# A change to a kernel

A Trainium2 kernel in raw Bass. Each change is traced through the code before it is run; then its result is given, and at the end why.

## The inputs

From the reference program:

~~~python
D_MODEL = 1024
BATCH = 1
SEQ = 256
DEPTH = 2
N_MIXERS = 4
D_FF = 2816
EPS = 1e-6
S5_GROUP = 16
S5_GROUPS = D_MODEL // S5_GROUP
S5_STATE = 64
DT_MIN = 1e-3
DT_MAX = 1e-1
CONV_W = 31
GM_CHUNK = 128
GM_E = 2 * D_MODEL
GM_HEADS = 8
HEAD_DIM = 64
AT_HEADS = D_MODEL // HEAD_DIM
PATTERNS = ((128, 1), (512, 4), (2048, 16))
N_PATTERNS = len(PATTERNS)
BLOCK = 128
NUM_BUCKETS = 32
MAX_DISTANCE = 2048
N_A_LAYERS = DEPTH // 2
N_B_LAYERS = DEPTH - N_A_LAYERS
ALPHA = (2.0 * DEPTH) ** 0.25
BETA = (8.0 * DEPTH) ** -0.25
LN_EPS = 1e-5
NEG_INF = -1e30
RET_HEADS = 4
RET_QK_DIM = D_MODEL // RET_HEADS
RET_V_DIM = 2 * D_MODEL // RET_HEADS
RET_CHUNK = 128
RET_IN = 2 * RET_HEADS * RET_QK_DIM + 2 * RET_HEADS * RET_V_DIM
NSA_HEADS = 16
NSA_GROUPS = 4
NSA_REP = NSA_HEADS // NSA_GROUPS
NSA_HEAD_DIM = D_MODEL // NSA_HEADS
N_BRANCH = 3
CMP_STRIDE = 16
CMP_LEN = 2 * CMP_STRIDE
CMP_HIDDEN = 256
SLC_BLOCK = 64
SLC_TOPK = 16
WINDOW = 512
Q_BLOCK = 128
PEER_HEADS = 8
def setup_inputs(seed=0):
    out = dict(first_inputs(seed))
    for name, value in second_inputs(seed + 1).items():
        if name != "x":
            out[name + "_2"] = value
    return out
def setup_inputs(seed=0):
    import zlib
    import numpy as np
    out = dict(_drawn_inputs(seed))
    spreads = {}
    factors = {'s5_a_re': 200.0,
     's5_b_glu': 8.0,
     'cv_b_in': 6.198,
     'cv_dw_b': 3.854,
     'cv_ln_b': 6.541,
     'cv_b_out': 4.499,
     'ada_b_2': 3.247,
     'kv_ada_b_2': 29.218,
     'cmp_pe_2': 8.0,
     'cmp_b1_2': 64.0,
     's5_a_im': 15.884,
     's5_log_dt': 15.933,
     's5_b_re': 23.762,
     's5_b_im': 24.406,
     's5_c_re': 23.658,
     's5_c_im': 24.693}
    for name, (base, spread) in spreads.items():
        noise = np.random.default_rng([zlib.crc32(name.encode()), seed]).standard_normal(out[name].shape)
        drawn = base * np.exp(spread * noise) if base else spread * noise
        out[name] = jnp.asarray(drawn.astype(out[name].dtype))
    for name, factor in factors.items():
        out[name] = (out[name] * factor).astype(out[name].dtype)
    return out
~~~

## The kernel

This version passes the check below. Parts that the changes do not touch are left out, as marked.

~~~python
from contextlib import ExitStack, contextmanager
import numpy as np
import concourse.bass as bass
from concourse import mybir
ALU = mybir.AluOpType
ACT = mybir.ActivationFunctionType
AX = mybir.AxisListType
F32 = mybir.dt.float32
F32R = mybir.dt.float32r
U32 = mybir.dt.uint32
I32 = mybir.dt.int32
P = 128
# ... lines 13 to 56 left out
    _at += _n
NCOLS = _at
ROWS = {}
for _i, _name in enumerate(["post00", "post01", "post02", "post10", "post11", "post12", "cv_b_out"]
                           + [f"ln_{a}{l}{j}" for l in range(2) for j in range(2) for a in "gb"]):
    ROWS[_name] = _i
class Kernel:
    pass
class Ring:
    def __init__(self, k, total):
        self.k, self.total = k, total
        self.landed = [k.nc.alloc_semaphore(f"landed{j}") for j in range(RING)]
        self.hi_done = k.nc.alloc_semaphore("hi_done")
        self.lo_done = k.nc.alloc_semaphore("lo_done")
        self.used = k.nc.alloc_semaphore("used")
        self.early = k.nc.alloc_semaphore("early")
        self.issued = self.next = self.n_early = self.split_to = 0
    def take(self, n):
        first = self.next
        self.next += n
        return first
    def part(self, n, half, lo):
        return self.k.parts[:, (2 * n + half) % HALVES, lo, :]
    def raw(self, n, half):
        return self.k.ring[:, n % RING, half * HALF:(half + 1) * HALF]
    def wait_split(self, pe, n, half, i=0):
        pe.wait_ge(self.lo_done, 2 * n + half + 1 + 2 * RING * i)
    def wait_used(self, eng, n, more=0):
        eng.wait_ge(self.used, 2 * n + 2 + 2 * more)
    def split_hi(self, act, n, i=0):
        act.wait_ge(self.landed[n % RING], 16 * (n // RING + 1) + 16 * i)
        for half in range(2):
            if not known(i) or n >= 2:
                act.wait_ge(self.used, 2 * n + half - HALVES + 1 + 2 * RING * i)
            act.activation(self.part(n, half, 0), self.raw(n, half), ACT.Copy).then_inc(self.hi_done, 1)
    def split_lo(self, v, n, i=0):
        for half in range(2):
            v.wait_ge(self.hi_done, 2 * n + half + 1 + 2 * RING * i)
            v.tensor_tensor(self.part(n, half, 1), self.raw(n, half), self.part(n, half, 0).bitcast(F32),
                            ALU.subtract).then_inc(self.lo_done, 1)
    def lo_parts(self, eng, first, begin, end):
        if begin:
            eng.wait_ge(self.lo_done, 2 * (first + begin))
        def tile(f, j, i):
            self.split_lo(eng, first + begin + j, i)
        rounds(eng, end - begin, RING, tile)
    def stream(self, sp, early=(), late=()):
        for dst, src in early:
            sp.dma_start(dst, src).then_inc(self.early, 16)
            self.n_early += 16
        end = min(self.total, self.next + RING)
        n = self.issued
        def load(n, i=0):
            if not known(i) or n >= RING:
                sp.wait_ge(self.lo_done, 2 * (n - RING) + 2 + 2 * RING * i)
            sp.dma_start(self.k.ring[:, n % RING, :], self.k.dram["wts"][n + i * RING]).then_inc(self.landed[n % RING], 16)
        while n < end and n < RING:
            load(n)
            n += 1
        turns = (end - n - (2 * RING if late else 0)) // RING
        if turns > 1:
            with sp.Fori(0, turns) as i:
                for j in range(RING):
                    load(n + j, i)
            n += turns * RING
        for dst, src in late:
            sp.dma_start(dst, src).then_inc(self.early, 16)
            self.n_early += 16
        while n < end:
            load(n)
            n += 1
        self.issued = end
        if early or late:
            sp.wait_ge(self.early, self.n_early)
    def split_before(self, first):
        return max(0, self.split_to - first)
@contextmanager
def stage(k, names):
    nc = k.nc
    k.stages += 1
# ... lines 137 to 144 stand in the diff
    def done(self, ins):
        ins.then_inc(self.sem, 1)
        self.n += 1
    def wait(self):
        self.eng.wait_ge(self.sem, self.n)
    def link(self, ins):
        self.done(ins)
        self.wait()
def known(v):
    return isinstance(v, int)
def rounds(eng, n, unroll, body):
    full = n // unroll
    for j in range(min(unroll, n)):
        body(j, j, 0)
    if full > 2:
        with eng.Fori(1, full) as i:
            for j in range(unroll):
                body(i * unroll + j, j, i)
        first = full * unroll
    else:
        first = unroll
    for f in range(first, n):
        body(f, f % unroll, f // unroll)
def col(k, name, i):
    at = COLS[name]
    return k.cols[:, at + i:at + i + 1] if known(i) else k.cols[:, bass.ds(i + at, 1)]
def bc(ap, shape):
    return ap.broadcast_to(shape)
def rows_to_columns(k, src):
    with stage(k, "turned hi") as (s, block):
        @block.sync
        def _(sp):
            k.w.stream(sp)
        @block.tensor
        def _(pe):
            for c2 in range(KC // 2):
                for c in (2 * c2, 2 * c2 + 1):
                    for tt in range(TT):
                        at = (c % 2) * T + tt * P
                        last = pe.transpose(k.ps[:, 4 + c2, at:at + P], src[:, tt, c * P:(c + 1) * P], k.ident[:, :])
                last.then_inc(s["turned"], 1)
        two = lambda ap: ap.rearrange("p (c t) -> p c t", c=2)
        @block.scalar
        def _(act):
            for c2 in range(KC // 2):
                act.wait_ge(s["turned"], c2 + 1)
                act.activation(k.hT[:, 0, 2 * c2:2 * c2 + 2, :], two(k.ps[:, 4 + c2, :]), ACT.Copy).then_inc(s["hi"], 1)
        @block.vector
        def _(v):
            for c2 in range(KC // 2):
                v.wait_ge(s["hi"], c2 + 1)
                v.tensor_tensor(k.hT[:, 1, 2 * c2:2 * c2 + 2, :], two(k.ps[:, 4 + c2, :]),
                                k.hT[:, 0, 2 * c2:2 * c2 + 2, :].bitcast(F32), ALU.subtract)
def split_columns(k, src, n=KC):
    with stage(k, "hi") as (s, block):
        dst = [part(k, p, n, src.shape[2]) for p in range(2)]
        @block.sync
        def _(sp):
            k.w.stream(sp)
        @block.scalar
        def _(act):
            for h in range(2):
                c = slice(h * n // 2, (h + 1) * n // 2)
                act.activation(dst[0][:, c], src[:, c], ACT.Copy).then_inc(s["hi"], 1)
        @block.vector
        def _(v):
            for h in range(2):
                c = slice(h * n // 2, (h + 1) * n // 2)
                v.wait_ge(s["hi"], h + 1)
                v.tensor_tensor(dst[1][:, c], src[:, c], dst[0][:, c].bitcast(F32), ALU.subtract)
def part(k, lo, n, m):
    return k.hT[:, lo, :, :].rearrange("p c t -> p (c t)")[:, 0:n * m].rearrange("p (c t) -> p c t", c=n)
def products(pe, out, a, b, start, stop):
    for x, y in ((0, 0), (0, 1), (1, 0)):
        last = pe.matmul(out, a(x), b(y), start=start and x + y == 0, stop=stop and x == 1)
    return last
def residual_ln(k, gate, ln_g, ln_b, out):
    with stage(k, "g_in b_in moments rooted finished out_done dve") as (s, block):
        rows = out.rearrange("(a p) n -> p a n", p=P)
        aggr = lambda tt: k.stat[:, 24 + 2 * tt:26 + 2 * tt]
# ... lines 225 to 228 left out
        def _(sp):
            sp.dma_start(k.row[:, 0, :], k.dram["rows"][ROWS[ln_g]]).then_inc(s["g_in"], 16)
            sp.dma_start(k.row[:, 1, :], k.dram["rows"][ROWS[ln_b]]).then_inc(s["b_in"], 16)
            for n, (tt, cols) in enumerate(pieces):
                sp.wait_ge(s["finished"], n + 1)
                sp.dma_start(rows[:, tt, cols], k.x[:, tt, cols]).then_inc(s["out_done"], 16)
            sp.wait_ge(s["out_done"], 16 * len(pieces))
        @block.scalar
        def _(act):
            load_root_table(k, act)
            for tt in range(TT):
                act.wait_ge(s["moments"], tt + 1)
                act.activation(root(tt), aggr(tt)[:, 1:2], ACT.Sqrt, bias=k.eps[:, 2:3]).then_inc(s["rooted"], 1)
# ... lines 242 to 281 left out
class Entry:
    sems = "e_biased e_gained e_squared e_rooted e_updated e_normed e_turned e_hi e_lo e_dve"
# ... lines 284 to 360 left out
        def _(pe):
            warm(k, pe, first, WARM if post else 0)
            for tt in range(TT):
                pe.wait_ge(s["e_normed"], tt + 1)
                for kc in range(KC):
                    last = pe.transpose(turned(kc)[:, tt * P:(tt + 1) * P], k.tmp[:, tt, kc * P:(kc + 1) * P], k.ident[:, :])
                    if tt == TT - 1 and of_bank(kc) == kc + 1:
                        last.then_inc(s["e_turned"], 1)
def ln_row(k, n):
    return k.big[:, 28672 + 1024 * n:29696 + 1024 * n]
def ln_loads(k, gate, which=None):
# ... lines 372 to 375 left out
class ModEntry:
    sems = "e_gained e_squared e_rooted e_updated e_inverse e_normed e_turned e_value e_odd e_hi e_lo e_dve e_rows"
# ... lines 378 to 380 left out
        at = kc // 2 % 2 * T
# ... lines 382 to 476 left out
        def _(pe):
            warm(k, pe, first, WARM_LN if ln else WARM)
            for tt in range(TT):
                if ln:
                    pe.wait_ge(s["e_normed"], tt + 1)
                    if tt:
                        pe.wait_ge(s["e_squared"], 2)
                else:
                    pe.wait_ge(s["e_updated"], tt + 1)
                    pe.wait_ge(s["e_rooted"], 2)
                for kc in range(KC):
                    last = pe.transpose(self.turned(kc)[:, tt * P:(tt + 1) * P], k.x[:, tt, kc * P:(kc + 1) * P], k.ident[:, :])
                    if tt == TT - 1 and kc % 4 == 3:
                        last.then_inc(s["e_turned"], 1)
# ... lines 491 to 501 left out
class SplitEntry:
    sems = "e_sum e_func e_hi e_lo"
# ... lines 504 to 525 left out
        def _(v):
            def add(kc):
                v.tensor_tensor(src[:, kc, :], src[:, kc, :], other[:, kc, :], ALU.add).then_inc(s["e_sum"], 1)
            if other is not None:
                add(0)
                add(1)
            if done < 1:
                k.w.split_lo(v, first)
            for kc in range(KC):
                if other is not None and kc + 2 < KC:
                    add(kc + 2)
                v.wait_ge(s["e_hi"], kc + 1)
                v.tensor_tensor(k.hT[:, 1, kc, :], src[:, kc, :], k.hT[:, 0, kc, :].bitcast(F32), ALU.subtract).then_inc(s["e_lo"], 1)
# ... lines 539 to 542 left out
def splitting(k, block, first, n, after=None, act_first=None, entry=None, ahead=0, beside=None):
# ... lines 544 to 549 left out
    def _(act):
        if act_first:
            act_first(act)
        for f in range(n):
            if after and f >= 2:
                after(act, f - 2)
            if f >= done_hi:
                k.w.split_hi(act, first + f)
        if ahead:
            k.w.split_hi(act, first + n)
        if after:
            for f in range(max(n - 2, 0), n):
                after(act, f)
        if ahead:
            load_root_table(k, act)
# ... lines 565 to 612 left out
def project_columns(k, n, evacuate, early=(), entry=None, ahead=0, finish=None):
    first = k.w.take(n)
    with stage(k, "stored " + (entry.sems if entry else "")) as (s, block):
# ... lines 616 to 618 left out
        def _(sp):
            k.w.stream(sp, early)
        @block.tensor
        def _(pe):
            def tile(f, j, i):
                if not known(f) or f >= 4:
                    pe.wait_ge(s["stored"], f - 3)
                column_product(k, pe, first + j, k.ps[:, 4 + j % 4, 0:T], i,
                               s["e_lo"] if entry and known(f) and f == 0 else None)
            rounds(pe, n, RING, tile)
# ... lines 629 to 638 left out
        splitting(k, block, first, n, after, entry=entry, ahead=ahead, beside=beside)
def project_rows(k, groups=1, evacuate=None, start=True, stop=True, ahead=0, late=(), entry=None, beside=None):
    n = KC * groups
    first = k.w.take(n)
    with stage(k, "stored beside " + (entry.sems if entry else "")) as (s, block):
# ... lines 644 to 646 left out
        def _(sp):
            k.w.stream(sp, (), late)
        @block.tensor
        def _(pe):
            for f in range(n):
                g, kc = f // KC, f % KC
                if g >= 2 and kc == 0:
                    pe.wait_ge(s["stored"], 4 * (g - 1))
                if entry:
                    pe.wait_ge(s["e_lo"], f + 1)
                row_product(k, pe, first + f, lambda tt, half: k.ps[:, 4 * (g % 2) + 2 * tt + half, :],
                            lambda lo, tt: k.hT[:, lo, kc, tt * P:(tt + 1) * P],
                            start and kc == 0, stop and kc == KC - 1)
# ... lines 660 to 666 left out
        splitting(k, block, first, n, after if evacuate else None, ahead=ahead, entry=entry,
                  beside=beside and (lambda v, f: beside(v, s["beside"], f)))
class ModAccumulation:
    sems = "mod_bias mod_used mod_landed0 mod_landed1 mod_landed2 mod_landed3"
# ... lines 671 to 675 left out
        at = MOD_AT + D * (m % MOD_BUFS)
# ... lines 677 to 713 left out
class ModSums:
# ... lines 715 to 719 left out
    def sums(self, pe, begin=0, end=None):
        k, n_rows = self.k, len(self.rows)
        end = n_rows if end is None else end
        for n in range(begin, end):
# ... lines 724 to 769 left out
class HeldUps:
# ... lines 771 to 782 left out
    def scalar(self, act, begin, end):
        for f in range(begin, end):
# ... lines 785 to 789 left out
    def lo_parts(self, eng, begin, end):
        self.k.w.lo_parts(eng, self.first, begin, end)
# ... lines 792 to 795 left out
        def _(sp):
            k.w.stream(sp)
        @block.tensor
        def _(pe):
            def item(f, j, i):
                pe.wait_ge(s["gated"], f + 1)
                row_product(k, pe, first + j, lambda tt, half: k.ps[:, 2 * tt + half, :],
                            lambda lo, tt: k.gatedT[:, j % 2, lo, tt * P:(tt + 1) * P], known(f) and f == 0, False, i)
            rounds(pe, items, RING, item)
        @block.scalar
        def _(act):
            def item(f, j, i):
                k.w.split_hi(act, first + j, i)
            rounds(act, items, RING, item)
        @block.vector
        def _(v):
            def item(f, j, i):
                k.w.split_lo(v, first + j, i)
            rounds(v, items, RING, item)
        @block.gpsimd
        def _(pool):
            def item(f, j):
                if f >= 2:
                    k.w.wait_used(pool, first + f - 2)
                a = src(f)
                pool.tensor_tensor(k.gatedT[:, j % 2, 0, :], a, bc(k.iota[:, 0:1], [P, T]), ALU.subtract).then_inc(s["gated_hi"], 1)
                pool.wait_ge(s["gated_hi"], f + 1)
                pool.tensor_tensor(k.gatedT[:, j % 2, 1, :], a, k.gatedT[:, j % 2, 0, :].bitcast(F32),
                                   ALU.subtract).then_inc(s["gated"], 1)
            for f in range(items):
                item(f, f % 2)
def gated_mlp(k, items, ups, func, factor, early=(), start=True, beside=None, entry=None, ahead=0, late=()):
# ... lines 828 to 836 left out
    names = ["activated multiplied gated_hi gated" + (" low_out summed" if paired else "")] + [x.sems for x in (beside, entry) if x]
# ... lines 838 to 841 left out
        def _(sp):
            k.w.stream(sp, early, late)
# ... lines 844 to 928 left out
        def _(v):
            def add(f, j):
                v.wait_ge(s["low_out"], f + 1)
                v.tensor_tensor(k.acted[:, j % 2, :], k.acted[:, j % 2, :], k.ps[:, 4 + j % 4, 0:T], ALU.add).then_inc(s["summed"], 1)
            def item(f, j):
                v.wait_ge(s["activated"], f + 1)
                v.tensor_tensor(k.acted[:, j % 2, :], k.acted[:, j % 2, :], factor(f, j % 4), ALU.mult).then_inc(s["multiplied"], 1)
            if beside:
                splits_beside(v, k.w.split_lo, item, beside.vector, done)
            else:
                splits(v, k.w.split_lo, add if paired else item, done, item if paired else None)
            if ahead:
                k.w.split_lo(v, first + n_tiles)
        @block.gpsimd
        def _(pool):
            def item(f, j, i):
                pool.wait_ge(s["multiplied"], f + 1)
                if not known(f) or f >= 2:
                    k.w.wait_used(pool, steady + per - 1 - 2 * per, f * per)
                pool.tensor_tensor(k.gatedT[:, j % 2, 0, :], k.acted[:, j % 2, :], bc(k.iota[:, 0:1], [P, T]),
                                   ALU.subtract).then_inc(s["gated_hi"], 1)
                pool.wait_ge(s["gated_hi"], f + 1)
                pool.tensor_tensor(k.gatedT[:, j % 2, 1, :], k.acted[:, j % 2, :], k.gatedT[:, j % 2, 0, :].bitcast(F32),
                                   ALU.subtract).then_inc(s["gated"], 1)
            if beside:
                beside.gpsimd(pool, s)
            rounds(pool, items, BODY, item)
# ... lines 956 to 982 left out
class ScanTables:
    sems = "bc_in dt_exp mag_exp red sines zeroed table summed placed"
    def __init__(self, k):
        big = k.big
        self.k, self.par, self.at = k, s5_par(k), ScanLayout(k)
# ... lines 988 to 1029 left out
        for dst, at, h in self.places[b]:
# ... lines 1031 to 1040 left out
        k, par, at = self.k, self.par, self.at
# ... lines 1042 to 1162 left out
def s5(k):
    at = ScanLayout(k)
# ... lines 1165 to 1168 left out
    with stage(k, "stored g_turned g_act g_dve moved " + entry.sems) as (s, block):
# ... lines 1170 to 1172 left out
        def _(sp):
            k.w.stream(sp)
        @block.tensor
        def _(pe):
            for f in range(KC):
                if f >= 4:
                    pe.wait_ge(s["stored"], f - 3)
                column_product(k, pe, first + f, k.ps[:, 4 + f % 4, 0:T], 0, s["e_lo"] if f == 0 else None)
            for n, (part, g) in enumerate(batches):
                if n >= 4:
                    pe.wait_ge(s["g_dve" if n % 2 else "g_act"], n // 2 - 1)
                for m in range(4):
                    last = pe.transpose(k.ps[:, n % 4, m * P:(m + 1) * P], turned[part][:, 4 * g + m, :], k.ident[:, :])
                last.then_inc(s["g_turned"], 1)
            warm(k, pe, first, 18)
# ... lines 1188 to 1193 left out
        splitting(k, block, first, KC, after, entry=entry)
        to = chunks.rearrange("p (c j) q -> p c j q", j=4)
# ... lines 1196 to 1198 left out
        def _(act):
            act.wait_ge(s["stored"], KC)
            for n in range(0, 16, 2):
                act.wait_ge(s["g_turned"], n + 1)
                act.activation(*put(n), ACT.Copy).then_inc(s["g_act"], 1)
                act.activation(*moves(KC - 2)[n], ACT.Copy)
        @block.vector
        def _(v):
            v.wait_ge(s["stored"], KC)
            for n in range(1, 16, 2):
                v.wait_ge(s["g_turned"], n + 1)
                v.tensor_copy(*put(n)).then_inc(s["g_dve"], 1)
                v.tensor_copy(*moves(KC - 2)[n])
        @block.gpsimd
        def _(pool):
            st = Steps(pool, s["moved"])
            for h in range(2):
                st.link(pool.tensor_tensor(at.skip[h].rearrange("p (s h) -> p s h", h=32), bc(cols_of("eye4", 32).unsqueeze(1), [P, 16, 32]),
                                   bc(cols_of("s5_d4", ST)[:, 16 * h:16 * h + 16].unsqueeze(2), [P, 16, 32]), ALU.mult))
            st.link(pool.memset(at.mult, 0.0))
            for c in range(0, KC - 2, 2):
                pool.wait_ge(s["stored"], c + 2)
                for move in moves(c):
                    st.link(pool.tensor_copy(*move))
# ... lines 1223 to 1225 left out
        def _(sp):
            k.w.stream(sp)
# ... lines 1228 to 1373 left out
def conv(k, mods):
# ... lines 1375 to 1397 left out
    with stage(k, names + Entry.sems + " " + MOD_SEMS) as (s, block):
# ... lines 1399 to 1402 left out
        def _(sp):
            k.w.stream(sp)
            mod.stored(sp)
# ... lines 1406 to 1602 left out
def retention_core(k, mods, qk, val, gate, dec):
# ... lines 1604 to 1621 left out
    with stage(k, names) as (s, block):
        mod = ModSums(k, mods, k.tmp[0:MOD_ROWS, 0, :], 0, (N_PEER1,), s)
        @block.sync
        def _(sp):
            k.w.stream(sp, (), ln_loads(k, 2, "00"))
            mod.stored(sp)
# ... lines 1628 to 1682 left out
        def _(act):
# ... lines 1684 to 1697 left out
            def weights(begin, end):
                for f in range(max(begin, done), end):
# ... lines 1700 to 1716 left out
        def _(pool):
            for f in range(done, 2):
                k.w.split_lo(pool, first + f)
            mod.gpsimd(pool)
            for f in range(2, n_tiles + 1):
                k.w.split_lo(pool, first + f)
# ... lines 1723 to 1759 left out
def peer(k, layer, norm, late, ahead):
# ... lines 1761 to 1786 left out
    with stage(k, "scored stored dve maxed exped picked turned " + HELD_SEMS) as (s, block):
        beside = HeldUps(k, HELD, func, W[:, PK - HELD:, :], 6, s)
        @block.sync
        def _(sp):
            k.w.stream(sp)
        @block.gpsimd
        def _(pool):
            beside.lo_parts(pool, 0, HELD_POOL)
# ... lines 1795 to 1811 left out
        def _(act):
            for n in range(8):
                if n == 4:
                    beside.scalar(act, 0, 1)
                act.wait_ge(s["scored"], n + 1)
                act.activation(sc_[:, n // 4, 4 * (n % 4):4 * (n % 4) + 4, :].rearrange("p c n -> p (c n)"),
                               k.ps[:, n % 4, :], ACT.Copy).then_inc(s["stored"], 1)
            beside.scalar(act, 1, HELD_EXP)
            act.wait_ge(s["maxed"], 1)
            act.activation(cv, cv, ACT.Exp).then_inc(s["exped"], 1)
            beside.scalar(act, HELD_EXP, HELD)
        @block.vector
        def _(v):
# ... lines 1825 to 1863 left out
            def select(side, op, keys_, values):
                for tt in range(TT):
# ... lines 1866 to 1868 left out
                    st.link(v.tensor_tensor(eq, eq, bc(values(tt).unsqueeze(2), [P, PH, PTOP, PTOP]), ALU.mult))
# ... lines 1870 to 1901 left out
        def _(sp):
            k.w.stream(sp)
# ... lines 1904 to 1929 left out
        def _(pool):
            def group(g, j, i):
                b = j % 2
                if not known(g) or g >= 2:
                    pool.wait_ge(s["scattered"], g - 1)
                second(pool, g, b, ON_GPSIMD).then_inc(s["second_p"], 1)
            for g in range(groups):
                group(g, g % 4, 0)
        @block.tensor
        def _(pe):
            def group(g, j, i):
                b = j % 2
                pe.wait_ge(s["second_v"], g + 1)
                pe.wait_ge(s["second_p"], g + 1)
                pe.wait_ge(s["second_a"], g + 1)
                if not known(g) or g >= 4:
                    pe.wait_ge(s["weighted"], g - 3)
                for q in range(4):
                    last = pe.matmul(k.ps[:, j, q * P:(q + 1) * P], one2[:, b, q, :], one1[:, b, q, :],
                                     start=True, stop=True)
                last.then_inc(s["scattered"], 1)
            rounds(pe, groups, 4, group)
# ... lines 1952 to 1997 left out
        def _(sp):
            k.w.stream(sp)
        @block.tensor
        def _(pe):
            for kc in range(KC):
                n, half = first + kc // 2, kc % 2
                k.w.wait_split(pe, n, half)
                for tt in range(TT):
                    last = products(pe, k.ps[:, tt, :], lambda lo: k.hT[:, lo, kc, tt * P:(tt + 1) * P],
                                    lambda lo: k.w.part(n, half, lo), kc == 0, kc == KC - 1)
                last.then_inc(k.w.used, 1)
# ... lines 2009 to 2013 left out
        splitting(k, block, first, 4, after, ahead=1)
        @block.vector
        def _(v):
            for c in range(2):
                for m in range(16):
                    v.tensor_scalar(blk[:, c, m, :].rearrange("p (g n) -> p g n", g=NG),
                                    kvs[:, 4 * c:4 * c + 4, 2 * m:2 * m + CS * (NCMP - 1) + 1:CS],
                                    col(k, "cmp_pe", 16 * c + m), None, ALU.add).then_inc(s["blocked"], 1)
# ... lines 2022 to 2028 left out
        def _(sp):
            sp.dma_start(w2k, k.dram["cmp_w2k"]).then_inc(s["w2_in"], 16)
            sp.dma_start(w2v, k.dram["cmp_w2v"]).then_inc(s["w2_in"], 16)
            k.w.stream(sp)
# ... lines 2033 to 2100 left out
def nsa(k):
# ... lines 2102 to 2131 left out
    names = "doubled cleared c_scored c_maxed c_exped c_picked c_turned c_kept c_dve gated scored dve minned exped scaled weighed turned back summed stored"
    with stage(k, names) as (s, block):
        @block.sync
        def _(sp):
            k.w.stream(sp)
        @block.tensor
        def _(pe):
# ... lines 2139 to 2166 left out
            def values(p):
# ... lines 2168 to 2205 left out
            for i in range(n_items + 3):
# ... lines 2207 to 2213 left out
                if i >= 4 and i % 2 == 0:
                    values((i - 4) // 2)
        @block.vector
        def _(v):
# ... lines 2218 to 2243 left out
            def keep(n, qt):
                v.wait_ge(s["c_turned"], n + 1)
                v.wait_ge(s["cleared"], TT)
# ... lines 2247 to 2252 left out
                m, o = i % HEADS_BUFS, (i - 1) % HEADS_BUFS
                if new:
                    qt, h = items[i]
                    nk = wide(qt)
                    block_ = two(score_bank(i), qt)[:, :, nk - P:nk]
                    v.wait_ge(s["scored"], i + 1)
                    st.done(v.tensor_tensor(block_, block_, bc(mask[:, T - P:T].unsqueeze(1), [P, 2, P]), ALU.add))
                if old:
                    v.wait_ge(s["exped"], 2 * i)
                    st.done(v.reciprocal(small[:, o, 6:8], small[:, o, 4:6]))
                st.wait()
                if new:
                    st.done(v.tensor_reduce(small[:, m, 0:2], two(score_bank(i), qt), AX.X, ALU.max))
                if old:
                    before = items[i - 1]
                    v.tensor_tensor(small[:, o, 8:10], small[:, o, 6:8], gate(before[0])[:, 1:3, before[1]],
                                    ALU.mult).then_inc(s["scaled"], 1)
                if new:
                    st.wait()
                    v.tensor_scalar(small[:, m, 2:4], small[:, m, 0:2], -1.0, None, ALU.mult).then_inc(s["minned"], 1)
                if i < TT:
                    keep(i, 1 - i)
        @block.gpsimd
        def _(pool):
            for qt in range(TT):
                pool.memset(csT[qt], 0.0).then_inc(s["cleared"], 1)
            blocks = lambda ap: ap.rearrange("p (g n) -> p g n", n=HD)
            for tt in range(TT):
                pool.tensor_copy(val2[:, tt].rearrange("p g (e n) -> p g e n", e=2),
                                 bc(blocks(k.val[:, tt, :]).unsqueeze(2), [P, 2 * NG, 2, HD])).then_inc(s["doubled"], 1)
            pool.tensor_copy(vc2.rearrange("p g (e n) -> p g e n", e=2),
                             bc(blocks(k.vc).unsqueeze(2), [P, NG, 2, HD])).then_inc(s["doubled"], 1)
            for i in range(n_items):
                qt, h = items[i]
                m = i % HEADS_BUFS
                pool.wait_ge(s["scaled"], i + 1)
                pool.tensor_tensor(two(pr[:, m], qt), two(pr[:, m], qt),
                                   bc(small[:, m, 8:10].unsqueeze(2), [P, 2, wide(qt)]), ALU.mult).then_inc(s["weighed"], 1)
            k.w.split_lo(pool, first + 1)
        @block.scalar
        def _(act):
            for n in range(split, 1):
                k.w.split_hi(act, first)
            for n, qt in enumerate((1, 0)):
                act.wait_ge(s["c_maxed"], n + 1)
                act.activation(cs[qt][:, :, 0:NCMP], cs[qt][:, :, 0:NCMP], ACT.Exp).then_inc(s["c_exped"], 1)
            k.w.wait_used(act, first)
            for tt in range(TT):
                act.activation(gates[:, tt, :], k.ps[:, tt, 0:48], ACT.Sigmoid).then_inc(s["gated"], 1)
            for i in range(n_items + 5):
                if i < n_items:
                    qt, h = items[i]
                    nk, m = wide(qt), i % HEADS_BUFS
                    act.wait_ge(s["minned"], i + 1)
                    if i >= HEADS_BUFS:
                        act.wait_ge(s["turned"], i - HEADS_BUFS + 1)
                    for b in range(2):
                        act.activation(pr[:, m, b * nk:(b + 1) * nk], score_bank(i)[:, b * nk:(b + 1) * nk], ACT.Exp,
                                       bias=small[:, m, 2 + b:3 + b], accum_out=small[:, m, 4 + b:5 + b]).then_inc(s["exped"], 1)
                j = i - 2
                if 0 <= j < n_items:
                    qt, h = items[j]
                    act.wait_ge(s["turned"], j + 1)
                    if j >= HEADS_BUFS:
                        act.wait_ge(s["summed"], (j - HEADS_BUFS) // 2 + 1)
                    act.activation(prT[:, j % HEADS_BUFS, 0:2 * wide(qt)], k.ps[:, 6 + j % 2, 0:2 * wide(qt)],
                                   ACT.Copy).then_inc(s["back"], 1)
                j = i - 5
                if j >= 0 and j % 2 == 0 and j + 1 < n_items:
                    qt, h = items[j]
                    act.wait_ge(s["summed"], j // 2 + 1)
                    for e in range(2):
                        last = act.activation(oT[rows(e), h // 2, queries(qt)], k.ps[rows(e), (j // 2) % 2, e * P:(e + 1) * P],
                                              ACT.Copy)
                    last.then_inc(s["stored"], 1)
            k.w.split_hi(act, first + 1)
    project_rows(k, ahead=1, late=ln_loads(k, 10, "10"), entry=SplitEntry(k, oT))
def build(nc, dram, out, total):
    with ExitStack() as ctx:
        def sb(name, shape, dt=F32):
# ... lines 2333 to 2338 stand in the diff
        k.parts = sb("parts", [P, HALVES, 2, HALF], F32R)
        k.tmp = sb("tmp", [P, TT, D])
        k.big_t = sb("big", [P, PK * T])
        k.big = k.big_t[:, :]
        k.ident = sb("ident", [P, P])
        k.iota = sb("iota", [P, P])
        k.acted = sb("acted", [P, 2, T])
        k.gatedT = sb("gatedT", [P, 2, 2, T], F32R)
        k.pickT = sb("pickT", [P, 3, T])
        k.cols = sb("cols", [P, NCOLS])
        k.stat = sb("stat", [P, 42])
        k.c_act = sb("c_act", [P, KC])
        k.select = sb("select", [P, 2 * MOD_ROWS - 1])
        k.eps = sb("eps", [P, 3])
        k.mod_cols = sb("mod_cols", [P, 14 * KC])
        k.gain = sb("gain", [P, len(NORMS), 2, KC])
        k.ps = ctx.enter_context(nc.psum_tensor("ps", [P, 8, 512], F32))
        k.row = k.big[:, 24576:26624].rearrange("p (a n) -> p a n", a=2)
        k.w = Ring(k, total)
        k.mod_rows = nc.dram_tensor("mod_rows", (14, D), F32).ap()
        k.kT = k.big[:, 16384:18432].rearrange("p (c t) -> p c t", c=8)
        k.val = k.big[:, 15360:16384].rearrange("p (c n) -> p c n", c=TT)
        k.kcT = k.big[:, 15104:15164]
        k.vc = k.big[:, 14848:15104]
        with stage(k, "in_ par_in") as (s, block):
            @block.scalar
            def _(act):
                par = s5_par(k)
                for n in (A_RE, A_IM, DT):
                    act.dma_start(par[:, n, :], dram["s5_par"][n]).then_inc(s["par_in"], 16)
                act.wait_ge(s["in_"], 64)
                act.activation(k.c_act[:, :], k.cols[:, COLS["c"]:COLS["c"] + KC], ACT.Silu)
                act.wait_ge(s["par_in"], 48)
            @block.vector
            def _(v):
                v.memset(k.select[:, 0:MOD_ROWS - 1], 0.0)
                v.memset(k.select[:, MOD_ROWS - 1:MOD_ROWS], 1.0)
                v.memset(k.select[:, MOD_ROWS:], 0.0)
                for m in (*ScanLayout(k).cx, ScanLayout(k).turned[0]):
                    v.memset(m, 0.0)
                v.memset(k.eps[:, 0:1], EPS)
                v.memset(k.eps[:, 1:2], 4 * EPS)
                v.memset(k.eps[:, 2:3], LN_EPS)
            @block.gpsimd
            def _(pool):
                pool.memset(ScanLayout(k).turned[1], 0.0)
                pool.memset(ScanLayout(k).outof[0][:, 0:ST // 2, :], 0.0)
            @block.sync
            def _(sp):
                sp.dma_start(k.x[:, :, :], k.dram["x_in"].rearrange("(a p) n -> p a n", p=P)).then_inc(s["in_"], 16)
                sp.dma_start(k.cols[:, :], k.dram["cols_in"]).then_inc(s["in_"], 16)
                sp.dma_start(k.ident[:, :], k.dram["ident_in"]).then_inc(s["in_"], 16)
                sp.dma_start(k.iota[:, :], k.dram["iota_in"]).then_inc(s["in_"], 16)
                k.w.stream(sp)
                sp.wait_ge(s["in_"], 64)
        mods = [ModAccumulation(k, *rows) for rows in (MOD_FFN01, MOD_FFN10, MOD_FFN11)]
        steps = [
            lambda: ffn(k, 0, 0, Entry(k, 0), beside=ScanTables(k)), lambda: s5(k),
            lambda: ffn(k, 0, 1, Entry(k, 2, True), beside=mods[0]),
            lambda: ffn(k, 1, 0, Entry(k, 3, True, 0.5), beside=mods[1]), lambda: conv(k, mods[:2]),
            lambda: ffn(k, 1, 1, Entry(k, 5, True, bias=True), beside=mods[2]),
            lambda: retention(k, mods[2:]), lambda: peer(k, 0, N_PEER0, ln_loads(k, 5, "01"), 1),
            lambda: (shared_kv(k), nsa(k)), lambda: peer(k, 1, N_PEER1, ln_loads(k, 13), 0),
            lambda: residual_ln(k, ln_row(k, 0), "ln_g11", "ln_b11", out),
        ]
        for step in steps:
            step()
def column_tiles(w):
    n = w.shape[1] // P
    return w.reshape(KC, P, n, P).transpose(2, 1, 0, 3).reshape(n, P, TILE)
def row_tiles(w):
    nk, g = w.shape[0] // P, w.shape[1] // TILE
    return w.reshape(nk, P, g, TILE).transpose(2, 0, 1, 3).reshape(g * nk, P, TILE)
def weave(ups, downs):
    out = [u[f] for f in range(2) for u in ups]
    for g in range(len(downs) - 2):
        out += [u[g + 2] for u in ups] + [downs[g]]
    return out + [downs[-2], downs[-1]]
def lay_out(a):
    tiles = []
# ... lines 2419 to 2517 left out
~~~

## The check

Each version is built for the chip and then run in the instruction-level simulator with its race detector on. The run must end, and the outputs must be finite and agree with the reference within bounds. A version can fail by a data race, a semaphore race, a deadlock, NaN or inf, wrong values, a read of memory that it has not written, or a refusal by the build. The simulator fills memory that was never written with NaN and refuses most reads of bytes that still belong to an earlier tile.

## Change 1, to the kernel above

~~~diff
--- before.py
+++ after.py
@@ -137,8 +137,15 @@
     sems = {n: nc.alloc_semaphore(f"{n}_{k.stages}") for n in names.split()}
     with nc.Block(no_gpsimd_drain=True) as block:
         yield sems, block
-    nc.clear_and_free_semaphores(list(sems.values()))
-    nc.all_engine_barrier()
+    numbers = sorted(x.num for x in sems.values())
+    begin = 0
+    for at in range(1, len(numbers) + 1):
+        if at == len(numbers) or numbers[at] != numbers[at - 1] + 1:
+            nc.gpsimd.sem_clear(range(numbers[begin], numbers[at - 1] + 1))
+            begin = at
+    for x in k.cleared:
+        nc.release_semaphore(x)
+    k.cleared = list(sems.values())
 class Steps:
     def __init__(self, eng, sem):
         self.eng, self.sem, self.n = eng, sem, 0
@@ -2333,6 +2340,7 @@
             return ctx.enter_context(nc.sbuf_tensor(name, shape, dt))
         k = Kernel()
         k.nc, k.stages, k.dram = nc, 0, dram
+        k.cleared = []
         k.ring = sb("ring", [P, RING, TILE])
         k.x = sb("x", [P, TT, D])
         k.hT = sb("hT", [P, 2, KC, T], F32R)
~~~

### Trace

1. The diff, hunk by hunk.
 - Hunk 1, end of `stage`: the calls `nc.clear_and_free_semaphores(...)` and `nc.all_engine_barrier()` go. A loop groups the stage's semaphore numbers into runs, and `nc.gpsimd.sem_clear(range(...))` clears each run. The semaphores in `k.cleared` are released, and `k.cleared` becomes this stage's list.
 - Hunk 2, `build`: `k.cleared = []`. No buffer, bank, shape or operand changes.

2. Does the grouping clear exactly the right numbers? Take numbers [20, 21, 22, 30].
 - at=1 and at=2 continue the run. At at=3, 30 differs from 23, so range(20, 23) is cleared and begin=3. At at=4 the end is met and range(30, 31) is cleared.
 - With one name, at=1 equals the length and one number is cleared. With none, range(1, 1) is empty.
 - Ring semaphores (`landed`, `hi_done`, `lo_done`, `used`, `early`) are not in `sems`. They lie outside every run, because a gap closes a run. They stay cumulative, as `wait_split` needs.

3. Is `k.cleared` written before its first read? `k.cleared = []` follows `k = Kernel()`. The first stage, `with stage(k, "in_ par_in")`, comes later in `build`, so its end reads an empty list.

4. Can a number be reused before its clear has taken effect? This is what the removed barrier guarded.
 - End of stage 1: Pool clears set S1, nothing is released, `cleared`=S1.
 - Stage 2 allocates S2 while S1 is still held, so the sets are disjoint. An engine that starts stage 2 before Pool has cleared S1 increments only S2 and ring semaphores.
 - End of stage 2: Pool clears S2, S1 is released, `cleared`=S2. Stage 3 may take S1's numbers.
 - Between S1's clear and stage 3 stands the end of stage 2's block, which Pool reaches only after issuing the clear of S1. In steady state stage n reuses numbers of stage n-2 or older in the same way.
 The deferred release therefore replaces the barrier, provided that the block end joins the engines.

5. Does the block end join them? Its code is not printed. In the old text, too, the clear came straight after the block, before the explicit barrier. Stage waits stand on five engines, for instance `sp.wait_ge(s["out_done"], 16 * len(pieces))`, and a clear without a join would race with them. The old clear's internals are unseen, so this supports the join but does not prove it.

6. Can the clear meet a late increment? DMAs on stage semaphores are waited out in the printed stages: `in_` to 64, `par_in` to 48, `out_done` in full. Pool's `gated`, `weighed` and `moved` increments have waits. The clear keeps its place after the block.

7. Which memory accesses lost the second barrier?
 - Writes without an increment exist: `act.activation(*moves(KC - 2)[n], ACT.Copy)`, `v.tensor_copy(*moves(KC - 2)[n])`, and the first stage's vector memsets. They rest on the block end.
 - For Pool, `no_gpsimd_drain=True` is a real suspicion: could a write still be in flight when another engine enters the next stage? Most Pool writes are signalled: `st.link` waits for each step, `split_lo` increments `lo_done`, and `gated` is awaited by TensorE.
 - The exceptions in the printed lines are the first stage's memsets of `turned[1]` and `outof[0]`. `turned` is transposed in `s5`, after the first `ffn`, where Pool does later work that TensorE awaits through `gated`. The Trainium skill's GPSIMD page says each core takes its share of N+1 only after its share of N, and completion needs all eight cores, so a later awaited Pool instruction covers those memsets.
 - The first writer into `outof[0]` after the memset is in omitted `ScanTables` lines. This leaves a residual risk, not a finding.

8. Is there room for two sets? The Trainium skill's overview gives 256 semaphores per core. The largest printed list is `nsa`'s 19 names or a `gated_mlp` with 4 names, `ScanTables` with 9 and `Entry` with 10, 23. Two such sets plus the ring's few stay below 60. How many the builder reserves is not printed.

9. Can the last stage hang? Its clear on Pool waits for nothing, and `residual_ln` waits for all output DMAs inside its block. The last set stays allocated, and no later stage needs it.

10. Weighing: no printed line shows a lost order. The riskiest access is the reuse of a cleared number, closed by `for x in k.cleared: nc.release_semaphore(x)` running one stage late, with a block end between. The unseen Pool drain and the `outof[0]` writers are the remaining doubt. The forecast is that the version passes; if it fails, a data race after an undrained Pool write is likeliest.

Verdict before the run: it passes the check (chance of passing: 71 in 100).

### Result

The version failed with a semaphore race.

~~~text
SemaphoreRace: DVE (I-15008) increments semaphore 105:lo_done from 754 to 755 and is not ordered after SP (I-25552)'s wait for it >= 754, which can be met by Pool (I-14341) (incremented it to 753), Pool (I-14343) (incremented it to 754) and also by Pool (I-14341) (incremented it to 753) and this update: on hardware the wait may pass after either.
~~~

## Trying a fix

Pool's two halves of tile 376 bring `lo_done` to 753 and 754. DVE's first half of tile 377 brings it to 755. SP waits for 754, and with 753 reached, either Pool's second or DVE's increment could supply the last count. `split_lo` makes DVE wait only for `hi_done`, which ACT raises independently of Pool. Stage ends hand over this way, likely here after `retention_core`, whose Pool loop ends at `first + n_tiles`; `nsa` also ends with `split_lo(pool, first + 1)`. The block has `no_gpsimd_drain=True`, so its end does not cover Pool's completion; removing `nc.all_engine_barrier()` exposed that. A repair must order each tile's increments after the preceding tile's. `split_lo` supplies this at every handover, whichever engine splits, without restoring the barrier.

~~~diff
--- before.py
+++ after.py
@@ -91,4 +91,6 @@
             act.activation(self.part(n, half, 0), self.raw(n, half), ACT.Copy).then_inc(self.hi_done, 1)
     def split_lo(self, v, n, i=0):
+        if not known(i) or n > 0:
+            v.wait_ge(self.lo_done, 2 * n + 2 * RING * i)
         for half in range(2):
             v.wait_ge(self.hi_done, 2 * n + half + 1 + 2 * RING * i)
~~~

Before tile 377, DVE now waits for `lo_done` at 754, so its increment to 755 follows both Pool increments. The same chain covers `nsa` and looped tiles. The new wait could deadlock only if tiles were split out of ring order or an engine held back the previous tile, which the cumulative counts should already exclude. Some splitting lines are left out, and a hidden unsignalled Pool write may still race, so the pass is likely but not certain. Chance of passing: 74 in 100.

The patched version passed the check.

The run confirms the order through `lo_done`; neither the stage nor the handovers were tested singly, and the patched version was not run on a chip. The patch cures the fault but over-orders: a tile also waits for its own engine's previous tile. "A repair must order each tile's increments after the preceding tile's" is too strong: ordering them at a change of engine would do. Naming `retention_core` guessed at left-out lines. So did saying that removing `nc.all_engine_barrier()` exposed the fault, since the call removed with it may have ordered Pool too, and what the block end does with `no_gpsimd_drain=True` is not printed.

## Why change 1 failed

The rule comes from the message: an increment that a wait did not count must be ordered after that wait, or after the increments that it counted. DVE's had neither order.

Before the change, `clear_and_free_semaphores` and `all_engine_barrier()` stood between the stages and closed this; which of them did so is not printed.

A chip could be harmed (not run): SP may reload the ring slot while Pool still reads its second half, and TensorE's `wait_split` may pass before that half is written.

The trace in hindsight. Step 7 went wrong. It raised `no_gpsimd_drain=True`, then closed it with "Most Pool writes are signalled ... `split_lo` increments `lo_done`". A signal was taken for a completed order. Nobody asked who increments `lo_done` next. The printed tail of `nsa` ends Pool on `split_lo`, and the `SplitEntry` of the next `project_rows` has DVE code on the same counter (`k.w.split_lo(v, first)`, under `if done < 1`). That was a sign that two engines raise one counter across stages. It does not locate the fault: the `SplitEntry` split may be skipped there, the message names no stage, and the remaining DVE splits after it are not printed.

Steps 4 and 5 let the block end join the engines without separating arrival from completion. Step 4 is wrong that the deferred release replaces the barrier: the removed calls also kept the ring's increments in order from one stage to the next. Step 2 is right that no run clears the ring semaphores, but no later step asked about their increments. Step 6 asked only whether a clear could meet a late increment of a stage semaphore. The ring's counters are never cleared, so that question could not find this fault. Step 10 passed over the shared `lo_done` in the printed lines and is wrong to call the reuse of a cleared number the riskiest access. Its fallback, an undrained Pool write, came near, but the fault reported is a semaphore race and not a data race.

Step 8 miscounted: `nsa` lists 20 names, not 19. Its conclusion does not depend on that. The memset doubt in step 7 is not what the message reports; the patch places no wait for those memsets, and the patched version passes the check.

To carry over. When a barrier between stages is removed and Pool is not drained at the block end, check each counter that outlives the stage and is raised by Pool and then by another engine: the second engine's increment must be ordered after Pool's have completed, or after the waits that do not count it but that it could help to satisfy.
